# A change to a kernel

A Trainium2 kernel in raw Bass. Each change is traced through the code before it is run; then its result is given, and at the end why.

## The inputs

From the reference program:

~~~python
D_MODEL = 1024
BATCH = 1
SEQ = 512
DEPTH = 1
GLA_HEADS = 4
GLA_KEY_DIM = D_MODEL // 2
GLA_VALUE_DIM = D_MODEL
GLA_HEAD_K = GLA_KEY_DIM // GLA_HEADS
GLA_HEAD_V = GLA_VALUE_DIM // GLA_HEADS
GATE_RANK = 16
GATE_NORMALIZER = 16.0
CHUNK = 64
POOL_GROUPS = 4
POOL_WIDTH = D_MODEL // 2
POOL_GROUP_W = POOL_WIDTH // POOL_GROUPS
POOL_OUT_GROUP_W = D_MODEL // POOL_GROUPS
POOL_WINDOWS = (2, 4, 8, 16)
N_BRANCHES = 2
D_FF = -(-8 * D_MODEL // (3 * 256)) * 256
IN_WIDTH = 2 * GLA_KEY_DIM + 2 * GLA_VALUE_DIM + 2 * GATE_RANK + POOL_WIDTH + N_BRANCHES * D_MODEL
EPS = 1e-6
ATTN_HEADS = 8
ATTN_HEAD_DIM = 64
ATTN_WIDTH = ATTN_HEADS * ATTN_HEAD_DIM
DILATED_PATTERNS = ((128, 1), (512, 4), (2048, 16))
ATTN_BLOCK = 128
N_BUCKETS = 32
MAX_DISTANCE = 2048
NEG_INF = -1e30
HGRN_HEADS = 8
HGRN_KEY_DIM = 128
HGRN_VAL_DIM = 128
HGRN_FDIM = HGRN_HEADS * HGRN_KEY_DIM
HGRN_WIDTH = HGRN_HEADS * HGRN_VAL_DIM
HGRN_CHUNK = 64
_drawn_inputs = setup_inputs
def setup_inputs(seed=0):
    out = dict(first_inputs(seed))
    for name, value in second_inputs(seed + 1).items():
        if name != "x":
            out[name + "_2"] = value
    return out
def setup_inputs(seed=0):
    import zlib
    import numpy as np
    out = dict(_drawn_inputs(seed))
    spreads = {}
    factors = {'b_decay_fwd': 5.754,
     'b_decay_bwd': 5.541,
     'gla_norm': 3.584,
     'b_ada_2': 3.353,
     'norm_g_2': 2.896,
     'hgrn_onorm_g_2': 4.064,
     'hgrn_lb_2': 5.58}
    for name, (base, spread) in spreads.items():
        noise = np.random.default_rng([zlib.crc32(name.encode()), seed]).standard_normal(out[name].shape)
        drawn = base * np.exp(spread * noise) if base else spread * noise
        out[name] = __import__('jax').numpy.asarray(drawn.astype(out[name].dtype))
    for name, factor in factors.items():
        out[name] = (out[name] * factor).astype(out[name].dtype)
    return out
~~~

## The kernel

This version passes the check below. Parts that the changes do not touch are left out, as marked.

~~~python
import concourse.bass as bass
from concourse import mybir
from contextlib import ExitStack
import math
import numpy as np
P = 128
DM = 1024
L = 512
KT = DM // P
TT = L // P
GLA_HEADS, DK, DV, CHUNK = 4, 128, 256, 64
NCH = L // CHUNK
RANK = 16
LR = 2 * RANK
# ... lines 15 to 17 left out
D_FF = 2816
FT = D_FF // P
# ... lines 20 to 42 left out
U_LR, U_HEAD, U_C, U_POOL, U_BR, U_OUT = 0, 1, 17, 23, 24, 28
U_FIN, U_FOUT, U_ATT, U_HG, U_G2 = 32, 54, 70, 78, 94
U_BA, U_BB, U_OUT2, U_END = 102, 104, 108, 112
def first_tile(u):
    if u == 0:
        return 0
    if u <= U_POOL:
        return 2 * u - 1
    if u <= U_FOUT:
        return 53 + 2 * (u - U_BR)
    if u <= U_ATT:
        return 113 + (u - U_FOUT)
    if u <= U_BA:
        return 129 + 2 * (u - U_ATT)
    if u == U_BA + 1:
        return 197
    return 201 + 2 * (u - U_BB)
def shape_constants():
    f = np.float32
    ident = np.eye(P, dtype=f)
# ... lines 63 to 94 left out
def build(nc, inp, out):
# ... lines 96 to 102 left out
    raw = at("raw", 0, [P, 2, 16 * P])
    whi = at("whi", 16, [P, 2, 16 * P], f32r)
    wlo = at("wlo", 32, [P, 2, 16 * P], f32r)
    hhi = at("hhi", 48, [P, KT, L], f32r)
    hlo = at("hlo", 64, [P, KT, L], f32r)
# ... lines 108 to 110 left out
    ident = at("ident", S0, [P, P])
# ... lines 112 to 114 left out
    vcol = at("vcol", S0 + 1, [P, P])
# ... lines 116 to 138 left out
    vrow = at("vrow", A0 + 32, [P, P])
# ... lines 140 to 149 left out
    wlr = at("wlr", A0 + 58, [P, KT, LR])
# ... lines 151 to 216 left out
    with ctx:
        acc = [ctx.enter_context(nc.psum_tensor(f"acc{b}", [P, L], f32)) for b in range(4)]
        M = [ctx.enter_context(nc.psum_tensor(f"mid{b}", [P, L], f32)) for b in range(4)]
# ... lines 220 to 223 left out
        s_unit_in = [sem(f"unit_in{b}") for b in range(2)]
# ... lines 225 to 227 left out
        s_acc_full = sem("acc_full")
# ... lines 229 to 313 left out
        s_lr_in = sem("lr_in")
# ... lines 315 to 327 left out
        s_norm_lo = sem("norm_lo")
# ... lines 329 to 346 left out
        s_rows_in = sem("rows_in")
        s_col_mm = sem("col_mm")
        s_cols = sem("cols")
# ... lines 350 to 352 left out
        s_unit_hi = sem("unit_hi")
        s_unit_lo = sem("unit_lo")
# ... lines 355 to 370 left out
        def later(n):
            return not isinstance(n, int) or n > 0
        def x_rms_done(t):
            return (3, 5, 8, 10)[t]
        def nth(n):
            return n * KT
# ... lines 377 to 383 stand in the diff
            return M[d][:, n * DV:(n + 1) * DV] if n < 2 else M[2][:, d * DV:(d + 1) * DV]
        def cols(t, k):
            return t[:, ds(k, 1), :].rearrange("p a n -> p (a n)") if not isinstance(k, int) else t[:, k, :]
# ... lines 387 to 390 left out
        def used_before(u, lin=None):
            if isinstance(u, int) and lin is None:
                return first_tile(u - 1) if u >= 2 else 0
            return lin
        def split_hi(act, u, slot, n=16 * P, lin=None, head=False):
            act.wait_ge(s_unit_in[slot], (head_count if head else unit_count)(u, slot))
            if later(used_before(u, lin)):
                act.wait_ge(s_acc_full, used_before(u, lin))
            nc.scalar.activation(whi[:, slot, 0:n], raw[:, slot, 0:n], ACT.Copy).then_inc(s_unit_hi, 1)
        def split_lo(pool, u, slot, n=16 * P):
            pool.wait_ge(s_unit_hi, u + 1)
            nc.gpsimd.tensor_tensor(wlo[:, slot, 0:n], raw[:, slot, 0:n], whi[:, slot, 0:n].bitcast(f32),
                                    ALU.subtract).then_inc(s_unit_lo, 1)
        def unit_count(u, slot):
            if isinstance(u, int):
                return 32 * ((u + 1) // 2) if u < U_POOL else 32 * (u // 2)
            return (u - slot) * 16
        def head_count(u, slot):
            return unit_count(u, slot) if isinstance(u, int) else (u + 1 - slot) * 16
        def raw_free(sp, u):
            if later(u - 1):
                sp.wait_ge(s_unit_lo, u - 1)
        def pe_tile(bank, slot, j, nk, ncol, xh, xl):
            for k in range(nk):
                h = whi[:, slot, k * ncol + j * P:k * ncol + (j + 1) * P]
                lo = wlo[:, slot, k * ncol + j * P:k * ncol + (j + 1) * P]
                nc.tensor.matmul(acc[bank][:, :], h, xh[:, k, :], start=(k == 0), stop=False)
                nc.tensor.matmul(acc[bank][:, :], h, xl[:, k, :], start=False, stop=False)
                last = nc.tensor.matmul(acc[bank][:, :], lo, xh[:, k, :], start=False, stop=(k == nk - 1))
            last.then_inc(s_acc_full, 1)
        def pe_part(bank, slot, j, k0, k1):
            for k in range(k0, k1):
                ws = slice(k * 2 * P + j * P, k * 2 * P + (j + 1) * P)
                nc.tensor.matmul(acc[bank][:, :], whi[:, slot, ws], hhi[:, k, :], start=(k == 0), stop=False)
                nc.tensor.matmul(acc[bank][:, :], whi[:, slot, ws], hlo[:, k, :], start=False, stop=False)
                last = nc.tensor.matmul(acc[bank][:, :], wlo[:, slot, ws], hhi[:, k, :], start=False,
                                        stop=(k == KT - 1))
            if k1 == KT:
                last.then_inc(s_acc_full, 1)
        def pe_values(bank, slot, pair, xh, xl):
            for t in (2 * pair, 2 * pair + 1):
                o = acc[bank][:, (t % 2) * DV:(t % 2 + 1) * DV]
                for k in range(KT):
                    h, lo = whi[:, slot, k * DV:(k + 1) * DV], wlo[:, slot, k * DV:(k + 1) * DV]
# ... lines 435 to 438 left out
            last.then_inc(s_acc_full, 1)
        def kview(w, c0, n):
            return w.rearrange("(k p) n -> p k n", p=P)[:, :, ds(c0, n)]
        def rawk(slot, nk, ncol, j0=0, n=None):
            return raw[:, slot, 0:nk * ncol].rearrange("p (k n) -> p k n", k=nk)[:, :, j0:j0 + (n or ncol)]
        def TL(u0, c, per=0, i=0):
            t = first_tile(u0) + c
            if isinstance(i, int):
                t += per * i
                return t % 4, t + 1, t // 4
            return t % 4, t + 1 + i * per, t // 4 + i * (per // 4)
# ... lines 450 to 461 left out
        def row_load(eng, name, r):
# ... lines 463 to 465 left out
            eng.dma_start(vrow[r:r + v.shape[0], :], v).then_inc(s_rows_in, 16)
        block = ctx.enter_context(nc.Block())
        @block.sync
        def _(sp):
            def load(u, slot, src, nk=KT, ncol=2 * P):
                raw_free(sp, u)
                sp.dma_start(rawk(slot, nk, ncol), src).then_inc(s_unit_in[slot], 32)
            def load_pair(u, slot, w, ca, cb):
                raw_free(sp, u)
                sp.dma_start(rawk(slot, KT, 2 * P, 0, P), kview(w, ca, P)).then_inc(s_unit_in[slot], 16)
                sp.dma_start(rawk(slot, KT, 2 * P, P, P), kview(w, cb, P)).then_inc(s_unit_in[slot], 16)
            xn = inp["x"][0].rearrange("(t p) d -> t p d", p=P)
            sp.dma_start(ident[:, :], inp["ident"]).then_inc(s_first_in, 16)
            for t in range(TT):
                sp.dma_start(xnat[:, t, :], xn[t]).then_inc(s_x_in[t], 16)
            sp.dma_start(wlr[:, :, :], kview(w_in, C_LR, LR)).then_inc(s_lr_in, 16)
            sp.dma_start(lr_sum[:, :], inp["strip_sum"]).then_inc(s_lr_in, 16)
# ... lines 483 to 520 left out
            def ffn_out_load(i, j):
# ... lines 522 to 524 left out
                sp.dma_start(rawk(j % 2, half, P), kview(src, i * 256 + (j // 2) * P, P))\
                    .then_inc(s_unit_in[j % 2], 32)
# ... lines 527 to 542 left out
            sp.wait_ge(s_acc_full, first_tile(U_ATT))
# ... lines 544 to 558 left out
            for wide, row in ((alpha_row, alpha_dram), (gain_row, inp["final_g_2"])):
                sp.dma_start(wide[:, :], bass.AP(tensor=row.tensor, offset=0, ap=[[0, P], [1, DM]]))\
                    .then_inc(s_rows_in, 16)
# ... lines 562 to 571 left out
        def _(act):
# ... lines 573 to 586 left out
            def norm_hi(n):
                for k in range(KT):
                    act.wait_ge(s_norm_ht, nth(n - 1) + k + 1)
                    A(hhi[:, k, :], nht[:, k % 2, :], ACT.Identity, bias=mod[:, k:k + 1]).then_inc(s_norm_hi, 1)
            nc.scalar.preload_act_table_set(LN_EXP)
            act.wait_ge(s_consts, 1)
            for t in range(TT):
# ... lines 594 to 603 left out
                if t == 0:
                    act.wait_ge(s_col_mm, 1)
                    A(vcol[:, R_NM:R_NM + KT], M[0][:, 0:KT], ACT.Copy).then_inc(s_cols, 1)
            act.wait_ge(s_cols, 1)
            for k in range(KT):
# ... lines 609 to 624 stand in the diff
            def head_evict_qk(h):
                for c, dst, sc in ((0, gq, DK ** -0.5), (1, gk, 1.0)):
                    b, full, _ = TL(U_HEAD, c, 8, h)
                    act.wait_ge(s_acc_full, full)
                    if later(h):
                        act.wait_ge(s_der, h * 6)
                    A(dst[:, :], acc[b][:, :], ACT.Copy, scale=sc).then_inc(s_acc_free[b], 1)
            for i in range(8):
                if i == 4:
                    head_evict_qk(0)
                    split_hi(act, 3, 0)
                if i == 7:
                    split_hi(act, 4, 1)
# ... lines 638 to 641 left out
                A(t, M[i % 4][:, :], ACT.Abs, bias=vcol[:, R_BF + i:R_BF + i + 1]).then_inc(s_la_abs, 1)
# ... lines 643 to 650 left out
            A(small[:, 24:32], vcol[:, R_C:R_C + KT], ACT.Sigmoid).then_inc(s_csig, 1)
            def head_evict_ga(h):
                for c in range(2):
                    b, full, _ = TL(U_HEAD, 2 + c, 8, h)
                    act.wait_ge(s_acc_full, full)
                    A(cols(sig_ga, h * 2 + c), acc[b][:, :], ACT.Sigmoid).then_inc(s_acc_free[b], 1)
            def head_evict_v(h):
                for c in range(2):
                    b, full, _ = TL(U_HEAD, 4 + c, 8, h)
                    act.wait_ge(s_acc_full, full)
# ... lines 661 to 663 left out
            def head_evict_r(h):
                for c in range(2):
                    b, full, _ = TL(U_HEAD, 6 + c, 8, h)
                    act.wait_ge(s_acc_full, full)
# ... lines 668 to 684 left out
            def gla_kdT(g):
                for d in range(2):
                    act.wait_ge(s_kd_tr, g * 2 + d + 1)
                    A(kdT[:, d, :, :].rearrange("p t k -> p (t k)"), M[d][:, :], ACT.Copy).then_inc(s_kdT, 1)
# ... lines 689 to 721 left out
            for j in range(2):
                split_hi(act, U_C + j + 1, (j + 1) % 2)
                for c in range(2):
                    b, full, _ = TL(U_C, 2 * j + c)
                    act.wait_ge(s_acc_full, full)
                    act.wait_ge(s_upad_zero, 1)
                    A(upad[:, 2 * j + c, PAD:PAD + L], acc[b][:, :], ACT.Copy).then_inc(s_acc_free[b], 1)
                if j == 0:
                    gla_kdT(g)
            for j in range(4):
                if j < 3:
                    split_hi(act, U_C + 3 + j, (3 + j) % 2)
                else:
                    act.wait_ge(s_pw_in, 16)
                    act.wait_ge(s_b_ready, 8)
                    A(pwhi[:, :], pwraw[:, :], ACT.Copy).then_inc(s_unit_hi, 1)
# ... lines 738 to 742 left out
                if j == 2:
                    for m in range(NG):
                        act.wait_ge(s_gfin, 2 * GLA_HEADS + 1)
                        act.wait_ge(s_pooled, m + 1)
                        A(phi[:, m, :], upad[:, m, PAD:PAD + L], ACT.Copy).then_inc(s_p_hi, 1)
                    for k in range(KT):
                        A(ohi[:, k, :], o_all[:, k, :], ACT.Copy).then_inc(s_o_hi, 1)
                for c in range(2):
                    b, full, _ = TL(U_C, 4 + 2 * j + c)
                    act.wait_ge(s_acc_full, full)
                    act.wait_ge(s_der, 6 * GLA_HEADS)
                    A(gbm[:, 2 * j + c, :], acc[b][:, :], ACT.Sigmoid).then_inc(s_acc_free[b], 1)
            for j in range(4):
                split_hi(act, U_BR + j + 1, (j + 1) % 2, lin=first_tile(U_POOL) if j == 0 else None)
                for c in range(2):
                    k = 2 * j + c
                    act.wait_ge(s_merged, k + 1)
                    A(mhi[:, k, :], sig_ga[:, k, :], ACT.Copy).then_inc(s_merge_hi, 1)
            act.wait_ge(s_merge_lo, KT)
            for j in range(4):
                for k in (2 * j, 2 * j + 1):
                    act.wait_ge(s_x_tr, KT + k + 1)
                    A(xres[:, k, :], M[k % 4][:, :], ACT.Copy).then_inc(s_x_res, 1)
# ... lines 766 to 889 left out
            def hg_evict_f(h):
                b, full, _ = TL(U_HG, 1, 4, h)
                act.wait_ge(s_acc_full, full)
# ... lines 893 to 895 left out
            def hg_evict_q(h):
                b, full, _ = TL(U_HG, 0, 4, h)
                act.wait_ge(s_acc_full, full)
# ... lines 899 to 903 left out
            def hg_evict_i(g):
                b, full, _ = TL(U_HG, 2, 4, g)
                act.wait_ge(s_acc_full, full)
                if not later(g):
                    act.wait_ge(s_av_tr, A_HEADS // 2)
                A(hi_[:, :], acc[b][:, :], ACT.Copy).then_inc(s_acc_free[b], 1)
            def hg_evict_z(g):
                b, full, _ = TL(U_HG, 3, 4, g)
                act.wait_ge(s_acc_full, full)
# ... lines 913 to 942 left out
            def hg_copies(g):
                act.wait_ge(s_h_itr, g + 1)
                A(hit[:, :, :].rearrange("p t v -> p (t v)"), M[0][:, :], ACT.Copy).then_inc(s_h_cp, 1)
                act.wait_ge(s_h_ktr, g + 1)
                A(hkT[:, :, :].rearrange("p t k -> p (t k)"), M[1][:, :], ACT.Copy).then_inc(s_h_cp, 1)
# ... lines 948 to 962 left out
            def gate_evict(k):
                b, full, _ = TL(U_G2, k)
                act.wait_ge(s_acc_full, full)
# ... lines 966 to 990 left out
            for j in range(2, 8):
# ... lines 992 to 996 left out
                if j == 5:
                    act.wait_ge(s_h_out, H_HEADS + 1)
                    for k in range(AW // P):
                        A(oahi[:, k, :], oa[:, k, :], ACT.Copy).then_inc(s_oa_hi, 1)
            for k in range(KT):
                A(hhi[:, k, :], ob[:, k, :], ACT.Copy).then_inc(s_ob_hi, 1)
            for u in range(U_BA, U_OUT2):
                split_hi(act, u + 1, (u + 1) % 2)
                if u > U_BB:
                    act.wait_ge(s_ob_lo, KT)
                    for k in (2 * (u - U_BB - 1), 2 * (u - U_BB - 1) + 1):
                        act.wait_ge(s_x_tr, 2 * KT + k + 1)
                        A(xmn[:, :, k * P:(k + 1) * P], M[k % 4][:, :].rearrange("p (t c) -> p t c", c=P), ACT.Copy)\
                            .then_inc(s_xm_nat, 1)
                if u >= U_BB:
                    for c in range(2):
                        k = 2 * (u - U_BB) + c
                        act.wait_ge(s_merge2, k + 1)
                        A(nhi[:, k, :], sgb[:, k, :], ACT.Copy).then_inc(s_n_hi, 1)
            split_hi(act, U_OUT2 + 1, 1)
            for k in (KT - 2, KT - 1):
                act.wait_ge(s_x_tr, 2 * KT + k + 1)
                A(xmn[:, :, k * P:(k + 1) * P], M[k % 4][:, :].rearrange("p (t c) -> p t c", c=P), ACT.Copy)\
                    .then_inc(s_xm_nat, 1)
# ... lines 1021 to 1027 stand in the diff
                    act.wait_ge(s_z_sq, h * TT + t)
# ... lines 1029 to 1034 stand in the diff
                act.wait_ge(s_z_sq, TT + t + 1)
                act.wait_ge(s_norm_rs, 3)
                A(xrs[:, t:t + 1], aden[:, 1, t:t + 1], ACT.Ln, bias=xss[:, t:t + 1], scale=1.0 / DM)\
                    .then_inc(s_ln, 1)
# ... lines 1039 to 1041 left out
                act.wait_ge(s_y_nat, t + 1)
                A(ynat[:, t, 0:L], ynat[:, t, 0:L], ACT.Copy, scale=xrs[:, t:t + 1]).then_inc(s_y_act, 1)
        @block.vector
        def _(dve):
# ... lines 1046 to 1055 stand in the diff
            V.memset(eps_col[:, :], EPS).then_inc(s_consts, 1)
            V.memset(eps2_col[:, :], EPS * EPS).then_inc(s_consts, 1)
            V.memset(gfac[:, :, :, :], 1.0).then_inc(s_consts, 1)
            V.memset(one_col[:, :], 1.0).then_inc(s_consts, 1)
# ... lines 1060 to 1073 left out
            def norm_split(n, g, rs=nrs, shift=False):
                def low(k):
                    dve.wait_ge(s_norm_hi, nth(n + 1) + k + 1)
                    h = hhi[:, k, :].bitcast(f32)
                    if shift:
                        V.scalar_tensor_tensor(hlo[:, k, :], nht[:, k % 2, :], mod[:, k:k + 1], h, ALU.add,
                                               ALU.subtract).then_inc(s_norm_lo, 1)
                    else:
                        V.tensor_tensor(hlo[:, k, :], nht[:, k % 2, :], h, ALU.subtract).then_inc(s_norm_lo, 1)
                for k in range(KT):
                    if k > 1:
                        dve.wait_ge(s_norm_lo, nth(n + 1) + k - 1)
# ... lines 1086 to 1105 left out
            dve.wait_ge(s_cols, 1)
            for k in range(KT):
                dve.wait_ge(s_norm_hi, k + 1)
                V.scalar_tensor_tensor(hlo[:, k, :], x_bank(k)[:, :], vcol[:, R_NM + k:R_NM + k + 1],
                                       hhi[:, k, :].bitcast(f32), ALU.mult, ALU.subtract).then_inc(s_norm_lo, 1)
# ... lines 1111 to 1113 left out
            dve.wait_ge(s_cols, 2)
            for i in range(8):
# ... lines 1116 to 1121 left out
                V.tensor_tensor(m[:, :], m[:, :], lt[:, i % 2, :], ALU.subtract).then_inc(s_la, 1)
# ... lines 1123 to 1126 left out
            dve.wait_ge(s_cols, 2)
# ... lines 1128 to 1130 left out
            V.tensor_tensor(lbt[:, 3, :], lb0, lbt[:, 2, :], ALU.subtract).then_inc(s_lb, 1)
            V.tensor_tensor(lbt[:, 4, :], lb1, lbt[:, 2, :], ALU.subtract).then_inc(s_lb, 1)
            dve.wait_ge(s_csig, 1)
            V.tensor_tensor(silu_c, vcol[:, R_C:R_C + KT], small[:, 24:32], ALU.mult).then_inc(s_silu_c, 1)
# ... lines 1135 to 1143 left out
            def gla_derive(h):
                dve.wait_ge(*moved(U_HEAD, 0, 8, h))
                dve.wait_ge(*moved(U_HEAD, 1, 8, h))
# ... lines 1147 to 1229 left out
            for m, w in enumerate(POOL_WINDOWS):
# ... lines 1231 to 1254 left out
                V.scalar_tensor_tensor(u[:, PAD:L - PAD], sums[:, PAD:L - PAD], 1.0 / w, u[:, PAD:L - PAD],
                                       ALU.mult, ALU.subtract).then_inc(s_pool_mid, 1)
                dve.wait_ge(s_pool_edge, 2 * m + 2)
                for side, c0 in ((0, 0), (1, L - PAD)):
                    V.tensor_tensor(u[:, c0:c0 + PAD], edges[:, side * PAD:(side + 1) * PAD], u[:, c0:c0 + PAD],
                                    ALU.subtract).then_inc(s_pool_side if side == 0 else s_pooled, 1)
# ... lines 1261 to 1273 left out
            for k in range(KT):
                b, full, free = TL(U_POOL, k)
                dve.wait_ge(s_acc_full, full)
# ... lines 1277 to 1279 left out
            for k in range(KT):
                b, full, free = TL(U_BR, k)
                dve.wait_ge(s_acc_full, full)
# ... lines 1283 to 1287 left out
                V.tensor_tensor(mlo[:, k, :], sig_ga[:, k, :], mhi[:, k, :].bitcast(f32), ALU.subtract)\
                    .then_inc(s_merge_lo, 1)
            norm_zero(0)
            for k in range(KT):
                b, full, free = TL(U_OUT, k)
                dve.wait_ge(s_acc_full, full)
# ... lines 1294 to 1297 left out
                V.scalar_tensor_tensor(hlo[:, k, :], xres[:, k, :], vcol[:, R_NF + k:R_NF + k + 1],
                                       hhi[:, k, :].bitcast(f32), ALU.mult, ALU.subtract).then_inc(s_norm_lo, 1)
            def ada_tile(n, slot):
# ... lines 1301 to 1304 left out
                dve.wait_ge(s_ada_step, n * 3 + 1)
                V.tensor_tensor(w[:, 0:4, :], w[:, 0:4, :], w[:, 4:8, :], ALU.add).then_inc(s_ada_step, 1)
                dve.wait_ge(s_ada_step, n * 3 + 2)
                V.tensor_tensor(w[:, 0:2, :], w[:, 0:2, :], w[:, 2:4, :], ALU.add).then_inc(s_ada_step, 1)
# ... lines 1309 to 1315 stand in the diff
                    bu, full, ufree = TL(U_FIN, 2 * j + 1, 4, i)
                    dve.wait_ge(s_norm_rs, 1)
                    dve.wait_ge(s_acc_full, gfull)
                    V.tensor_tensor(fsg[:, j, :], acc[bg][:, :], nrs[:, :], ALU.mult).then_inc(s_f_norm, 1)
# ... lines 1320 to 1322 left out
                    dve.wait_ge(s_acc_full, full)
                    dve.wait_ge(s_acc_free[bg], gfree + 1)
                    V.tensor_tensor(faa[:, j, :], fsg[:, j, :], acc[bu][:, :], ALU.mult)\
                        .then_inc(s_acc_free[bu], 1)
# ... lines 1327 to 1332 stand in the diff
            V.memset(faa[:, 1, :], 0.0).then_inc(s_mid_acc, 1)
            dve.wait_ge(s_norm_zero, 2)
            def ffn_out(i, last=False):
                for j in range(4):
                    b, full, free = TL(U_FOUT, j, 4, i)
                    dve.wait_ge(s_acc_full, full)
# ... lines 1339 to 1341 left out
                    if later(i * 4 + j):
# ... lines 1343 to 1360 left out
            dve.wait_ge(s_f_norm, FT + 1)
            ffn_out(0)
            dve.wait_ge(s_ada_used, FT + 2)
            V.tensor_tensor(mod[:, :], M[2][:, 0:24], vcol[:, R_ADA:R_ADA + 24], ALU.add).then_inc(s_mod, 1)
# ... lines 1365 to 1368 left out
            V.tensor_tensor(mid_col, g2_col, vcol[:, R_NFIN:R_NFIN + KT], ALU.mult).then_inc(s_mod, 1)
# ... lines 1370 to 1379 left out
            dve.wait_ge(s_unit_hi, U_ATT + 2)
            dve.wait_ge(s_unit_lo, U_ATT + 1)
            V.tensor_tensor(wlo[:, 1, :], raw[:, 1, :], whi[:, 1, :].bitcast(f32), ALU.subtract).then_inc(s_unit_lo, 1)
# ... lines 1383 to 1439 left out
            def hg_factors(g):
# ... lines 1441 to 1450 left out
                V.tensor_tensor(hkd[:, :].rearrange("p (n c) -> p n c", c=P),
                                b[:, :, P - 1:P].to_broadcast([P, TT, P]), b, ALU.subtract).then_inc(s_h_df, 1)
                for lev in range(LEVELS):
# ... lines 1454 to 1459 left out
                    V.tensor_tensor(ww[:, :, half:], bb[:, :, half:], mid, ALU.subtract).then_inc(s_h_df, 1)
# ... lines 1461 to 1544 left out
            for k in range(KT):
                b, full, _ = TL(U_BA, k)
                dve.wait_ge(s_acc_full, full)
                dve.wait_ge(*moved(U_G2, k))
                V.tensor_tensor(sga[:, k, :], sga[:, k, :], acc[b][:, :], ALU.mult).then_inc(s_acc_free[b], 1)
            for k in range(KT):
                b, full, free = TL(U_BB, k)
                dve.wait_ge(s_acc_full, full)
# ... lines 1553 to 1558 left out
                V.tensor_tensor(nlo[:, k, :], sgb[:, k, :], nhi[:, k, :].bitcast(f32), ALU.subtract)\
                    .then_inc(s_n_lo, 1)
            dve.wait_ge(s_rows_in, 12 * 16 + 32)
            dve.wait_ge(s_xm_nat, KT)
            def z_tile(h, t):
                b, full, free = TL(U_OUT2, h * TT + t)
                z, cs = ynat[:, t, h * L:(h + 1) * L], slice(h * L, (h + 1) * L)
                dve.wait_ge(s_acc_full, full)
# ... lines 1567 to 1569 left out
            def y_first(t):
                dve.wait_ge(s_z_sq, t + 1)
                V.tensor_tensor(ynat[:, t, 0:L], ynat[:, t, 0:L], gain_row[:, 0:L], ALU.mult).then_inc(s_y_nat, 1)
            def y_second(t):
                dve.wait_ge(s_z_rs, t + 1)
                V.scalar_tensor_tensor(ynat[:, t, L:DM], ynat[:, t, L:DM], xrs[:, t:t + 1], gain_row[:, L:DM],
# ... lines 1576 to 1584 stand in the diff
                if t > 0:
                    y_second(t - 1)
            y_second(TT - 1)
        @block.gpsimd
        def _(pool):
            nc.gpsimd.memset(vrow[:, :], 0.0).then_inc(s_pool_prep, 1)
# ... lines 1591 to 1596 left out
            for c in range(3):
                pool.dma_start(wup[c * LR:c * LR + RANK, 0, :], inp["w_decay_up_fwd"][0]).then_inc(s_wup_in, 16)
                pool.dma_start(wup[c * LR + RANK:(c + 1) * LR, 1, :], inp["w_decay_up_bwd"][0]).then_inc(s_wup_in, 16)
            pool.dma_start(mask_src[:, :, :], inp["masks"]).then_inc(s_mask_src, 16)
# ... lines 1601 to 1606 stand in the diff
            lows = slice(2 * LR, 3 * LR)
# ... lines 1608 to 1614 stand in the diff
            with pool.Fori(0, GLA_HEADS) as i:
                split_lo(pool, i * 4 + 3, 0)
                split_lo(pool, i * 4 + 4, 1)
                split_lo(pool, i * 4 + 5, 0)
                pool.wait_ge(s_unit_lo, i * 4 + 7)
            for u in range(GLA_HEADS * 4 + 3, U_POOL):
                split_lo(pool, u, 1 - u % 2)
            pool.wait_ge(s_unit_hi, U_POOL + 1)
            nc.gpsimd.tensor_tensor(pwlo[:, :], pwraw[:, :], pwhi[:, :].bitcast(f32), ALU.subtract)\
                .then_inc(s_unit_lo, 1)
            def unit_pairs(start, end, n=16 * P):
# ... lines 1626 to 1633 stand in the diff
            with pool.Fori(0, H_HEADS) as i:
                split_lo(pool, i * 2 + (U_HG + 2), 0)
                pool.wait_ge(s_unit_lo, i * 2 + (U_HG + 4))
            unit_pairs(U_G2 + 2, U_END)
        @block.tensor
        def _(pe):
            mm = nc.tensor.matmul
            def tile(u0, c, slot, j, per=0, i=0, nk=KT, ncol=2 * P, xh=hhi, xl=hlo):
                b, _, free = TL(u0, c, per, i)
                if later(free):
                    pe.wait_ge(s_acc_free[b], free)
                pe_tile(b, slot, j, nk, ncol, xh, xl)
            def unit_as_ready(u0, slot, ready, base, per=2, xh=hhi, xl=hlo, nk=KT):
# ... lines 1647 to 1649 left out
                for k in range(nk):
                    pe.wait_ge(ready, base + k + 1)
                    for j, (b, free) in enumerate(banks):
# ... lines 1653 to 1655 left out
                        mm(o, whi[:, slot, js], xh[:, k, :], start=(k == 0), stop=False)
                        mm(o, whi[:, slot, js], xl[:, k, :], start=False, stop=False)
                        last = mm(o, wlo[:, slot, js], xh[:, k, :], start=False, stop=(k == nk - 1))
                        if k == nk - 1:
                            last.then_inc(s_acc_full, 1)
            def units(u0, n, xh=hhi, xl=hlo, nk=KT, ncol=2 * P, ready=None, base=0):
                per = ncol // P
                for m in range(n):
                    pe.wait_ge(s_unit_lo, u0 + m + 1)
# ... lines 1665 to 1669 left out
            def keep_clock(bank, n):
                for _ in range(n):
                    mm(bank[:, L - P:], ident[:, :], ident[:, :], start=True, stop=True, skip_group_check=True)
            def norm_mean(n):
# ... lines 1674 to 1676 left out
                if n == 1:
# ... lines 1678 to 1680 left out
                    keep_clock(M[0], 6)
# ... lines 1682 to 1685 left out
                    keep_clock(M[0], 10)
# ... lines 1687 to 1689 left out
            nc.tensor.transpose(M[0][:, 0:KT], grow[:, :], ident[0:KT, 0:KT]).then_inc(s_col_mm, 1)
            for t in range(TT):
                keep_clock(x_bank(KT - 1), (17, 0, 5, 0)[t])
                pe.wait_ge(s_x_n, t + 1)
                for k in range(KT):
                    if t == 0 and k == 4:
                        pe.wait_ge(s_cols, 1)
                    last = nc.tensor.transpose(x_bank(k)[:, t * P:(t + 1) * P], xnat[:, t, k * P:(k + 1) * P],
# ... lines 1698 to 1722 stand in the diff
            def first_lo(bank, j):
                for k in range(KT):
# ... lines 1725 to 1732 stand in the diff
            mm(M[2][0:A_HEADS, 0:BW - L], relb[0:N_BUCKETS + 1, :], hot[:, L:BW], start=True, stop=True)\
                .then_inc(s_bias_mm, 1)
            def head_tiles(h, c, j):
                tile(U_HEAD, c, c // 2 % 2, j, 8, h)
            def decay(i):
                if i == 1:
                    pe.wait_ge(s_cols, 2)
                if i == 2:
                    pe.wait_ge(s_bias_row, 2)
                if i > 3:
# ... lines 1743 to 1760 stand in the diff
                    if d == 0:
                        pe.wait_ge(s_gfin, g * 2 + 1)
                        pe.wait_ge(s_b_ready, 8)
                    for t in range(TT):
                        for c in range(2):
                            cs = slice(t * P + c * CHUNK, t * P + (c + 1) * CHUNK)
                            mm(M[2 + d][c * CHUNK:(c + 1) * CHUNK, cs], ke[:, d, cs], qe[:, d, cs], start=True,
                               stop=True, skip_group_check=True)
                for t in range(TT):
                    for d in range(2):
                        near = slice(t * P + d * CHUNK, t * P + (d + 1) * CHUNK)
                        far = slice(t * P + (1 - d) * CHUNK, t * P + (2 - d) * CHUNK)
                        last = mm(M[2 + d][d * CHUNK:(d + 1) * CHUNK, far], kd[:, d, near], qe[:, d, far], start=True,
                                  stop=True, skip_group_check=True)
# ... lines 1775 to 1777 left out
            def gla_key_transposes(g, d):
                pe.wait_ge(s_gfac, g * 6 + 3 * d + 2)
                for t in range(TT):
                    last = nc.tensor.transpose(M[d][:, t * P:(t + 1) * P], kf[:, d, t * P:(t + 1) * P], ident[:, :])
                last.then_inc(s_kd_tr, 1)
            def gla_kv(g):
                pe.wait_ge(s_kdT, g * 2 + 2)
                pe.wait_ge(*moved(U_HEAD, 4, 8, g))
                pe.wait_ge(*moved(U_HEAD, 5, 8, g))
                for d in range(2):
                    for n in range(2):
                        t = n if d == 0 else TT - 1 - n
                        last = mm(state_bank(d, n), kdT[:, d, t, :], gv[:, t, :], start=True, stop=True,
                                  skip_group_check=True)
                    last.then_inc(s_kv, 1)
                pe.wait_ge(s_gmask, g * 3 + 3)
                for d in range(2):
                    t = 2 - d
                    last = mm(state_bank(d, 2), kdT[:, d, t, :], gv[:, t, :], start=True, stop=True,
                              skip_group_check=True)
                last.then_inc(s_kv, 1)
            def gla_out(g):
                pe.wait_ge(s_gst, g * 6 + 6)
                for j in range(2):
                    js = slice(j * P, (j + 1) * P)
                    for t in range(TT):
                        mm(M[j][:, t * P:(t + 1) * P], gv[:, t, js], ga_sc[:, t, :], start=(t == 0), stop=False,
                           skip_group_check=True)
# ... lines 1806 to 1820 left out
            def head_iteration(h, gla):
                g = h - 1
                if gla:
                    pe.wait_ge(s_unit_lo, h * 4 + U_HEAD + 1)
# ... lines 1825 to 1827 left out
                pe.wait_ge(s_unit_lo, h * 4 + U_HEAD + 2)
# ... lines 1829 to 1844 left out
                pe.wait_ge(s_unit_lo, h * 4 + U_HEAD + 3)
# ... lines 1846 to 1849 left out
                pe.wait_ge(s_unit_lo, h * 4 + U_HEAD + 4)
# ... lines 1851 to 1858 left out
            pe.wait_ge(s_unit_lo, U_C + 1)
# ... lines 1860 to 1862 left out
            pe.wait_ge(s_unit_lo, U_C + 1 + 1)
# ... lines 1864 to 1870 left out
            for m in range(2, 6):
                pe.wait_ge(s_unit_lo, U_C + m + 1)
# ... lines 1873 to 1878 left out
            pe.wait_ge(s_unit_lo, U_POOL + 1)
            for gr_ in range(NG):
                pe.wait_ge(s_p_lo, gr_ + 1)
                for j in range(2):
# ... lines 1883 to 1888 left out
                    mm(acc[b][:, :], pwlo[:, ws], phi[:, gr_, :], start=False, stop=True)\
                        .then_inc(s_acc_full, 1)
# ... lines 1891 to 1904 left out
            def ada_tile(n, slot):
                pe.wait_ge(s_ada_sum, n + 1)
                mm(M[2][:, ds(n, 1)], ada[:, slot, 0, :], one_col[:, :], start=True, stop=True,
                   skip_group_check=True).then_inc(s_ada_used, 1)
            def gate_up(i, j):
                pe.wait_ge(s_unit_lo, i * 2 + U_FIN + j + 1)
                tile(U_FIN, 2 * j, j, 0, 4, i)
                tile(U_FIN, 2 * j + 1, j, 1, 4, i)
                ada_tile(i * 2 + j, j)
# ... lines 1914 to 2022 left out
            def hg_levels(g, levels):
# ... lines 2024 to 2027 left out
                for n in levels:
# ... lines 2029 to 2032 left out
                    for t in range(TT):
                        if n == 0:
                            for c in range(0, P, STRIP):
                                cs = slice(t * P + c, t * P + c + STRIP)
                                last = mm(M[2][c:c + STRIP, cs], hk[:, cs], hq[:, cs], start=True, stop=True,
                                          skip_group_check=True)
                        elif n <= S_LEVELS:
                            out = M[3][:, (n - 1) * 64 + t * 16:(n - 1) * 64 + (t + 1) * 16]
                            for c in range(0, P, STRIP):
                                cs = slice(t * P + c, t * P + c + STRIP)
                                last = mm(out[c:c + STRIP, :].rearrange("p (b c) -> p b c", c=half), hw[:, n - 1, cs],
                                          right_halves(hw[:, n - 1, cs], n - 1), start=True, stop=True,
                                          skip_group_check=True)
# ... lines 2046 to 2058 left out
            def hg_out(g):
# ... lines 2060 to 2062 left out
                for t in range(TT):
                    mm(M[2][:, t * P:(t + 1) * P], hit[:, t, :], hsc[:, t, :], start=(t == 0), stop=False,
                       skip_group_check=True)
# ... lines 2066 to 2159 left out
~~~

## The check

Each version is built for the chip and then run in the instruction-level simulator with its race detector on. The run must end, and the outputs must be finite and agree with the reference within bounds. A version can fail by a data race, a semaphore race, a deadlock, NaN or inf, wrong values, a read of memory that it has not written, or a refusal by the build. The simulator fills memory that was never written with NaN and refuses most reads of bytes that still belong to an earlier tile. The race detector takes semaphore waits and drains, with what follows from them, as order. Queue order serves between TensorE's matmuls and transposes, except in the row-tile case below; on another engine it does not order a compute instruction's write after an earlier compute instruction's read, whatever the distance. It also counts as data races, when nothing orders them, two engines on one PSUM bank and 32-partition quadrant, reads included; two matmuls from different row tiles of one tiling mode into one bank and quadrant; and two Pool instructions in which different Q7 cores both read or both write the same 16 partitions, the cores being counted from each operand's start partition. A wait on an engine's compute instruction covers its earlier compute instructions. Most reads of SBUF or PSUM bytes last written under another tensor's name are refused, padding included.

## Change 1, to the kernel above

~~~diff
--- before.py
+++ after.py
@@ -377,7 +377,7 @@
         def added(n):
             return n * KT - (n == 2)
         def x_bank(k):
-            return acc[k] if k < 4 else M[k - 4]
+            return acc[(1, 2, 0, 3)[k]] if k < 4 else M[k - 4]
         def score_bank(q, a):
             return {3: (a, 0), 2: (2 + a, 0), 0: (2 + a, 3 * P), 1: (a, 0)}[q]
         def state_bank(d, n):
@@ -609,16 +609,16 @@
                 act.wait_ge(s_x_tr, k + 1)
                 A(hhi[:, k, :], x_bank(k)[:, :], ACT.Identity, scale=vcol[:, R_NM + k:R_NM + k + 1])\
                     .then_inc(s_norm_hi, 1)
-            split_hi(act, 1, 0)
-            act.wait_ge(s_col_mm, 2)
-            A(vcol[:, KT:P], acc[3][:, KT:P], ACT.Copy).then_inc(s_cols, 1)
+            act.wait_ge(s_unit_hi, 2)
+            split_hi(act, 2, 1)
             b, full, _ = TL(U_LR, 0)
             act.wait_ge(s_acc_full, full)
             A(lrT[:, :], acc[b][:, :], ACT.Copy).then_inc(s_acc_free[b], 1)
+            act.wait_ge(s_col_mm, 2)
+            A(vcol[:, KT:P], acc[3][:, KT:P], ACT.Copy).then_inc(s_cols, 1)
             act.wait_ge(s_bias_mm, 2)
             A(brow[:, 0:L], M[3][0:A_HEADS, :], ACT.Copy).then_inc(s_bias_row, 1)
             A(brow[:, L:BW], M[2][0:A_HEADS, 0:BW - L], ACT.Copy).then_inc(s_bias_row, 1)
-            split_hi(act, 2, 1)
             act.wait_ge(s_lr3, 1)
             A(lr3[:, :], M[0][:, :], ACT.Copy).then_inc(s_lr3, 1)
             act.wait_ge(s_cols, 2)
@@ -1021,7 +1021,6 @@
             nc.scalar.preload_act_table_set(LN_EXP)
             act.wait_ge(s_out_half, 1)
             split_hi(act, U_OUT2 + 2, 0, lin=first_tile(U_OUT2))
-            split_hi(act, U_OUT2 + 3, 1, lin=first_tile(U_OUT2) + TT)
             def z_square(h, t):
                 act.wait_ge(s_z, h * TT + t + 1)
                 if h + t > 0:
@@ -1029,6 +1028,8 @@
                 A(zsq[:, :], ynat[:, t, h * L:(h + 1) * L], ACT.Square, accum_out=aden[:, h, t:t + 1])\
                     .then_inc(s_z_sq, 1)
             for t in range(TT):
+                if t == 2:
+                    split_hi(act, U_OUT2 + 3, 1, lin=first_tile(U_OUT2) + TT)
                 z_square(0, t)
             for t in range(TT):
                 z_square(1, t)
@@ -1046,10 +1047,10 @@
             V = nc.vector
             def hold(a=0):
                 V.memset(tick[:, a * 6:a * 6 + 1], 0.0)
-            def dve_low(u, slot):
+            def dve_low(u, slot, n=16 * P):
                 dve.wait_ge(s_unit_lo, u)
                 dve.wait_ge(s_unit_hi, u + 1)
-                V.tensor_tensor(wlo[:, slot, :], raw[:, slot, :], whi[:, slot, :].bitcast(f32), ALU.subtract)\
+                V.tensor_tensor(wlo[:, slot, 0:n], raw[:, slot, 0:n], whi[:, slot, 0:n].bitcast(f32), ALU.subtract)\
                     .then_inc(s_unit_lo, 1)
             for n, started in enumerate((s_gfin, s_a_out, s_apv, s_h_out, s_h_rs, s_unit_hi, s_unit_lo)):
                 V.memset(tick[:, n + 1:n + 2], 0.0).then_inc(started, 1)
@@ -1309,7 +1310,7 @@
                 dve.wait_ge(s_ada_step, n * 3 + 3)
                 V.tensor_tensor(w[:, 0, :], w[:, 0, :], w[:, 1, :], ALU.add).then_inc(s_ada_sum, 1)
             dve.wait_ge(s_silu_c, 1)
-            with dve.Fori(0, FT // 2) as i:
+            def gate_up(i, n=16 * P):
                 for j in range(2):
                     ada_tile(i * 2 + j, j)
                     bg, gfull, gfree = TL(U_FIN, 2 * j, 4, i)
@@ -1327,6 +1328,10 @@
                     dve.wait_ge(s_f_hi, i * 2 + j + 1)
                     V.tensor_tensor(cols(alo, i * 2 + j), faa[:, j, :], cols(ahi, i * 2 + j).bitcast(f32),
                                     ALU.subtract).then_inc(s_f_lo, 1)
+                    dve_low(i * 2 + (U_FIN + 2 + j), j, n)
+            with dve.Fori(0, FT // 2 - 1) as i:
+                gate_up(i)
+            gate_up(FT // 2 - 1, FT // 2 * P)
             V.tensor_tensor(nrs[:, :], nrs[:, :], nrs[:, :], ALU.mult).then_inc(s_f_norm, 1)
             dve.wait_ge(s_f_lo, FT)
             V.memset(faa[:, 0, :], 0.0).then_inc(s_norm_zero, 1)
@@ -1576,9 +1581,8 @@
                                        ALU.mult, ALU.mult).then_inc(s_y_dve, 1)
             for t in range(TT):
                 z_tile(0, t)
-                if t > 0:
-                    y_first(t - 1)
-            y_first(TT - 1)
+            for t in range(TT):
+                y_first(t)
             V.tensor_scalar(xss, aden[:, 0, :], 1.0 / DM, EPS, ALU.mult, ALU.add).then_inc(s_norm_rs, 1)
             for t in range(TT):
                 z_tile(1, t)
@@ -1601,6 +1605,9 @@
             e = inp["edge"]
             pool.dma_start(edge[:, :, :].rearrange("p g c -> p (g c)"),
                           bass.AP(tensor=e.tensor, offset=0, ap=[[0, P], [1, NG * 2 * PAD]])).then_inc(s_edge_in, 16)
+            pool.wait_ge(s_unit_in[0], 32)
+            nc.gpsimd.tensor_copy(whi[:, 0, :], raw[:, 0, :]).then_inc(s_unit_hi, 1)
+            split_lo(pool, 1, 0)
             pool.wait_ge(s_wup_in, 6 * 16)
             nc.gpsimd.tensor_copy(wup3[:, :, :], wup[:, :, :]).then_inc(s_pool_prep, 1)
             pool.wait_ge(s_pool_prep, 4)
@@ -1608,7 +1615,6 @@
             nc.gpsimd.tensor_tensor(wup3[lows, :, :], wup[lows, :, :], wup3[lows, :, :].bitcast(f32), ALU.subtract)\
                 .then_inc(s_pool_prep, 1)
             pool.wait_ge(s_pool_prep, 5)
-            split_lo(pool, 1, 0)
             split_lo(pool, 2, 1)
             pool.wait_ge(s_mask_src, 16)
             nc.gpsimd.tensor_copy(masks[:, :, :], mask_src[:, :, :]).then_inc(s_masks, 1)
@@ -1626,8 +1632,9 @@
                 with pool.Fori(0, (end - start) // 2) as i:
                     split_lo(pool, i * 2 + start, 0, n)
                     split_lo(pool, i * 2 + start + 1, 1, n)
-            unit_pairs(U_BR, U_FOUT)
-            unit_pairs(U_FOUT, U_ATT, FT // 2 * P)
+            unit_pairs(U_BR, U_FIN + 2)
+            pool.wait_ge(s_unit_lo, U_FOUT + 2)
+            unit_pairs(U_FOUT + 2, U_ATT, FT // 2 * P)
             split_lo(pool, U_ATT, 0)
             pool.wait_ge(s_unit_lo, U_ATT + 2)
             unit_pairs(U_ATT + 2, U_HG + 2)
@@ -1698,25 +1705,12 @@
                                                ident[:, :])
                     if t == TT - 1:
                         last.then_inc(s_x_tr, 1)
-            pe.wait_ge(s_lr_in, 32)
-            b, _, _ = TL(U_LR, 0)
-            strips = P // LR
-            pe.wait_ge(s_norm_lo, 1)
-            keep_clock(acc[b], 8)
-            for m in range(KT // strips):
-                pe.wait_ge(s_norm_lo, (m + 1) * strips)
-                for h in (hhi, hlo):
-                    for c in range(strips):
-                        k = m * strips + c
-                        last = mm(acc[b][c * LR:(c + 1) * LR, :], wlr[:, k, :], h[:, k, :].bitcast(f32),
-                                  start=(m == 0 and h is hhi), stop=(m == 1 and h is hlo), skip_group_check=True)
-                if m == 0:
-                    pe.wait_ge(s_rows_in, 12 * 16)
-                    nc.tensor.transpose(acc[3][:, 0:P], vrow[:, :], ident[:, :]).then_inc(s_col_mm, 1)
-                if m == 1:
-                    last.then_inc(s_acc_full, 1)
-            def first_hi(bank, j):
-                for k in range(KT):
+            b_q, _, _ = TL(U_HEAD, 0)
+            b_k, _, _ = TL(U_HEAD, 1)
+            pe.wait_ge(s_unit_hi, U_HEAD + 1)
+            for k in range(KT):
+                pe.wait_ge(s_norm_lo, max(k, 1) + 1)
+                for bank, j in ((b_q, 0), (b_k, 1)):
                     h = whi[:, 0, k * 2 * P + j * P:k * 2 * P + (j + 1) * P]
                     mm(acc[bank][:, :], h, hhi[:, k, :], start=(k == 0), stop=False)
                     mm(acc[bank][:, :], h, hlo[:, k, :], start=False, stop=False)
@@ -1725,8 +1719,18 @@
                     lo = wlo[:, 0, k * 2 * P + j * P:k * 2 * P + (j + 1) * P]
                     last = mm(acc[bank][:, :], lo, hhi[:, k, :], start=False, stop=(k == KT - 1))
                 last.then_inc(s_acc_full, 1)
-            b_q, _, _ = TL(U_HEAD, 0)
-            b_k, _, _ = TL(U_HEAD, 1)
+            pe.wait_ge(s_lr_in, 32)
+            b, _, _ = TL(U_LR, 0)
+            strips = P // LR
+            for m in range(KT // strips):
+                for h in (hhi, hlo):
+                    for c in range(strips):
+                        k = m * strips + c
+                        last = mm(acc[b][c * LR:(c + 1) * LR, :], wlr[:, k, :], h[:, k, :].bitcast(f32),
+                                  start=(m == 0 and h is hhi), stop=(m == 1 and h is hlo), skip_group_check=True)
+            last.then_inc(s_acc_full, 1)
+            pe.wait_ge(s_rows_in, 12 * 16)
+            nc.tensor.transpose(acc[3][:, 0:P], vrow[:, :], ident[:, :]).then_inc(s_col_mm, 1)
             pe.wait_ge(s_bias_src, 32)
             mm(M[3][0:A_HEADS, :], relb[0:N_BUCKETS + 1, :], hot[:, 0:L], start=True, stop=True)\
                 .then_inc(s_bias_mm, 1)
@@ -1743,18 +1747,15 @@
                     pe.wait_ge(s_b_ready, i - 3)
                 mm(M[i % 4][:, :], wup3[:, i // 4, (i % 4) * P:(i % 4 + 1) * P], lr3[:, :], start=True, stop=True)\
                     .then_inc(s_up_mm, 1)
-            pe.wait_ge(s_unit_hi, U_HEAD + 1)
-            first_hi(b_q, 0)
+            pe.wait_ge(s_unit_lo, U_HEAD + 1)
+            first_lo(b_q, 0)
             pe.wait_ge(*moved(U_LR, 0))
             mm(M[0][:, :], lr_sum[:, :], lrT[:, :], start=True, stop=True).then_inc(s_lr3, 1)
-            first_hi(b_k, 1)
+            first_lo(b_k, 1)
             pe.wait_ge(s_pool_prep, 5)
             pe.wait_ge(s_lr3, 3)
             for i in range(4):
                 decay(i)
-            pe.wait_ge(s_unit_lo, U_HEAD + 1)
-            first_lo(b_q, 0)
-            first_lo(b_k, 1)
             def gla_scores(g):
                 for d in range(2):
                     pe.wait_ge(s_der, g * 6 + 3 * d + 3)
~~~

### Trace

1. Hunks in order.
   - `x_bank`: k=0..3 now map to acc1, acc2, acc0, acc3.
   - Act prologue: `split_hi(1,0)` becomes `act.wait_ge(s_unit_hi, 2)`; `split_hi(2,1)` moves ahead of the `lrT` eviction; the `vcol` copy from acc3 moves after it.
   - Act tail: `split_hi(U_OUT2+3)` moves between `z_square(0,1)` and `z_square(0,2)`.
   - DVE: `dve_low` gains `n`; the FFN body becomes `gate_up` with a `dve_low` per j, as a 10-trip loop plus one unrolled call.
   - DVE tail: the four `y_first` follow the four `z_tile(0,t)`.
   - Pool: copies raw slot 0 to whi slot 0 and makes `split_lo(1,0)` early; `unit_pairs` skips units 34 to 55.
   - PE: head-0 hi products run per k before the LR strips, `keep_clock(acc[b], 8)` goes, `first_lo` calls move earlier.

2. Banks of the PE prologue. `TL(U_LR,0)` has t=0: acc0, full 1. `TL(U_HEAD,0)` has t=1: acc1, full 2. `TL(U_HEAD,1)`: acc2, full 3. Does the k=0 matmul with `start=True` strike x tiles still being read? acc1 and acc2 hold x tiles 0 and 1. The wait is `s_norm_lo >= max(0,1)+1 = 2`. DVE reaches 2 after reading tiles 0 and 1, each behind `dve.wait_ge(s_norm_hi, k + 1)`, so Act's reads of both are over too. For k=1 the wait is 2, for k=4 it is 5, for k=7 it is 8; each covers `hhi[:, k]` and `hlo[:, k]`. DVE and Act meanwhile read acc0, acc3 and M0 to M3, which PE does not write in that loop.

3. LR strips and the vrow transpose. Both waits on `s_norm_lo` inside the old strip loop are gone. The k=7 trip has already waited for 8 on the same queue, so acc0 (tile 2), acc3 (tile 3) and the M banks are free. Each of four 32-partition quadrants gets one start matmul (m=0, hhi), so accumulation is sound. The removed `keep_clock` produced nothing kept. The grow transpose in M0 is guarded by `pe.wait_ge(s_cols, 1)` at t=0, k=4, and x_bank(4) is still M0.

4. `s_acc_full` order. The hi loop carries no increment; LR gives 1, `first_lo(b_q)` 2, `first_lo(b_k)` 3. These match the full values of step 2. Act's `split_hi(2,1)` waits for `first_tile(1) = 1`, the LR tile. Does LR need anything Act does after that point? PE before it needs norm_lo 8, unit_hi 2, lr_in 32. Act has finished all norm_hi by then, and the other two come from Pool, DVE and DMA. No cycle. PE then issues the vrow transpose and bias matmuls, `first_lo`, and waits `moved(U_LR,0)`; Act evicts lrT before waiting on col_mm 2 and bias_mm 2, neither of which needs M0's lr product.

5. acc3 reuse. Act now reads acc3 later. Head tile c=2 is t=3 with free 0, so no acc_free wait protects it. `decay(1)` has `pe.wait_ge(s_cols, 2)`, and decays 0 to 3 run before the head tiles, so the read is finished first.

6. Pool's new copy. DVE's startup memsets give `s_unit_hi` 1 and `s_unit_lo` 1. Pool's copy gives the other unit_hi increment. Could a wait for 2 be met by a wrong pair? Act's first increment comes only after its own wait for 2, so value 2 needs exactly DVE's and Pool's. Act then raises it to 3, which `split_lo(2,1)` awaits. Raw is landed by `s_unit_in[0] >= 32`, equal to `unit_count(1,0)=32`. `split_lo` waits for 2 before reading whi. A Pool copy into an f32r tile has a sibling in `wup3`, whose `bitcast(f32)` is also subtracted; SBUF only, legal for Pool.

7. Reuse of slot 0. Unit 3's load waits `s_unit_lo >= 2`, and only DVE's memset and Pool's unit 1 can make that. Act's `split_hi(3,0)` waits acc_full `first_tile(2)=3`, after both first_lo groups. PE's `first_lo` waits `s_unit_lo >= 2`. The Q7 side: copy and subtract start at partition 0, and the `lows` operation starting at partition 64 sits behind `s_pool_prep` 4, which covers the earlier Pool work. Whether a hidden Pool memset before the copy starts elsewhere cannot be read.

8. FFN unit coverage. Pool: `unit_pairs(24,34)` is five trips, units 24 to 33. DVE: i=0 gives 34, 35; i=5 gives 44, 45; i=9 gives 52, 53; i=10 gives 54, 55 with n = 11*128 = 1408, the width the removed `unit_pairs(U_FOUT, …)` used. Pool waits `s_unit_lo >= 56`, then 56 to 69. Every unit appears once and slots are j = u%2.

9. Increment order across engines. After unit u the semaphore is u+1. `dve_low(34)` waits unit_lo 34, which is Pool's unit 33, and each following one waits its predecessor. Pool waits 56 before its next. No two increments are unordered in this range.

10. WAR on wlo in the FFN. `dve_low(34,0)` overwrites unit 32's low part. DVE has by then passed `gfull` and `full`, the two tiles of unit 32: t = 69 and 70, waits 70 and 71. For i=10, j=0 the tiles are those of unit 52. Raw: sync's load of unit 56 waits unit_lo 55, so DVE has finished reading slot 0; Act's rewrite of whi follows that load. All three buffers are ordered.

11. Can DVE's wait on `s_unit_hi` 35 deadlock? Act must split unit 34 without needing DVE's (0,1) work. Its inputs are raw unit 34 (load waits unit_lo 33, Pool's) and acc_full of unit 32, both available. PE's unit 33 needs unit_lo 34, also Pool's. Act's FFN loop and its splits of 54 and 55 are left out. The printed one-ahead habit, `split_hi(act, U_BR + j + 1, …)` before the evictions, would place unit 34 first at (0,1) and unit 55 at the start of the output phase, which makes no cycle. No printed line shows one.

12. Unrolled call. `TL(U_FIN, c, 4, 10)` with an integer takes `t += 40`; first_tile(32)=69, so 109 gives bank 1, full 110, free 27. The loop form gives the same: 69%4=1, 70+40=110, 17+10=27. `cols` has an integer branch.

13. Tail. `first_tile(108)=209`, so unit 111's split waits acc_full 213, all h=0 tiles. Those tiles need units 108 and 109 only, and DVE's `z_tile(0,t)` now runs without waiting for squares. Thus s_z 1 and 2 arrive, Act splits 111, then squares 2 and 3. `y_first(t)` still waits `s_z_sq >= t+1` before its in-place multiply. `y_first(3)` waits 4, so `tensor_scalar` on `aden[:, 0, :]` sees all four sums.

14. Weighing. Riskiest is the low split on DVE inside the FFN: the overwrite is closed by `dve.wait_ge(s_acc_full, full)` and the counting by `dve.wait_ge(s_unit_lo, u)`. The unseen Act order there leaves some deadlock risk. The prologue reuse of acc1 and acc2 is closed by `max(k, 1) + 1`. The forecast is a pass.

Verdict before the run: it passes the check (chance of passing: 80 in 100).

### Result

The version failed with a semaphore race.

~~~text
SemaphoreRace: Pool (I-3550) increments semaphore 236:unit_lo from 1 to 2 and is not ordered after SP (I-191)'s wait for it >= 1, which can be met by DVE (I-1853) (incremented it to 1) and also by this update: on hardware the wait may pass after either.
~~~

## Trying a fix

SP's `raw_free(sp, 2)` waits for `s_unit_lo` >= 1, which DVE's startup memset is meant to supply. Pool's `split_lo(pool, 1, 0)` adds the second count. It waits only for `s_unit_hi` >= 2, made of Pool's copy and DVE's memset on `s_unit_hi`; in the startup tuple `s_unit_lo` comes after `s_unit_hi`, so that wait does not cover its memset. Pool's increment is thus ordered after neither SP's wait nor the increment it counts. Before, Act's split of unit 1 followed `act.wait_ge(s_consts, 1)`, whose memsets follow the whole tuple; the new Pool `tensor_copy` bypasses that order. The repair must put Pool's increment after DVE's first one, and a direct wait does so at the racing instruction. For `s_unit_hi`, printed waits start at 2 and count both unordered increments, so they need no repair.

~~~diff
--- before.py
+++ after.py
@@ -1608,4 +1608,5 @@
             pool.wait_ge(s_unit_in[0], 32)
             nc.gpsimd.tensor_copy(whi[:, 0, :], raw[:, 0, :]).then_inc(s_unit_hi, 1)
+            pool.wait_ge(s_unit_lo, 1)
             split_lo(pool, 1, 0)
             pool.wait_ge(s_wup_in, 6 * 16)
~~~

Pool's increment to 2 now follows DVE's increment to 1, the one that SP's wait counts, so it cannot race with that wait. DVE's memset waits for nothing printed before it, so the new wait brings no cycle, and no count changes. What remains is a fault the first one hid: a Pool memset in left-out lines with another start partition, or Act's left-out order around the FFN low splits. The printed waits make a pass likely. Chance of passing: 83 in 100.

The patched version passed the check.

The run confirms that one wait before `split_lo(pool, 1, 0)` closes the race; the patched version was not run on a chip. The patch cures the reported race, since Pool's increment now follows the increment that SP's wait counts; as that wait guards no data, no computed value hangs on the repair. The try said that the repair must put Pool's increment after DVE's first one; an order after SP's wait would have served as well. It keeps all of change 1 and costs one more Pool wait, on a startup memset. The early `whi` copy stays ahead of that wait. No other printed place shows the slip. The risks that the forecast placed in left-out lines did not show.

## Why change 1 failed

For a wait for at least a count, an increment that the wait did not count is safe when it is ordered after the wait, or after the increments that the wait counted. It races only when it is ordered after neither. The order after SP's wait is therefore not required, and the passing patch does not supply it: nothing printed holds Pool until SP has passed.

Before the change, the second of the two orders protected these lines. It ran from DVE's `s_consts` memsets through Act's prologue and `split_hi(act, 1, 0)` to Pool. Program order on DVE put the startup increments ahead of the constants.

The wait at stake guards no data. `unit_count(2, 1)` is 32, so unit 2 is the first load of slot 1 and has no earlier occupant. A pass at 1 or at 2 permits the same load, whichever engine made the count. That harmlessness is read from the code, not run on a chip; the checker refuses the missing order regardless of what the wait guards.

The trace in hindsight. Step 6 left the gap, though what it says of `s_unit_hi` holds. It asked "Could a wait for 2 be met by a wrong pair?" for `s_unit_hi` alone and never asked about a wait for 1 on `s_unit_lo`, which the moved `split_lo` also raises. Step 7 began at "Unit 3's load waits `s_unit_lo >= 2`" and skipped unit 2, whose wait is 1. Both steps checked the inputs of the moved work and left that order unchecked. Step 14 then weighed only the FFN splits and the bank reuse, and its forecast of a pass was wrong.

Step 9 holds for its own range. There each `dve_low(u, ...)` waits for `s_unit_lo` at u, and Pool waits for `U_FOUT + 2` before it resumes, so each increment follows those that earlier waits counted. The same wait was missing at the startup handover from DVE to Pool, and the patched version adds it.

To carry over. When an increment of a shared counter moves earlier or to a different waiting chain, list every wait with a lower threshold on other engines, including one met by a startup increment that guards no data. Check that the moved increment is ordered after that wait or after the increments that the wait counts; an order after a neighbouring counter's increment need not cover them.
